# A change to a kernel

A Trainium2 kernel in raw Bass. Each change is traced through the code before it is run; then its result is given, and at the end why.

## The inputs

From the reference program:

~~~python
D_MODEL = 2048
BATCH = 1
SEQ = 256
DEPTH = 1
DILATED_GROUPS = ((128, 1), (512, 4), (2048, 16))
N_ATTN_GROUPS = len(DILATED_GROUPS)
HEADS_PER_GROUP = 4
HEAD_DIM = 128
N_ATTN_HEADS = N_ATTN_GROUPS * HEADS_PER_GROUP
QKV_W = N_ATTN_HEADS * HEAD_DIM
ATTN_OUT = HEADS_PER_GROUP * HEAD_DIM
REL_BUCKETS = 32
REL_MAX_DIST = 2048
D_INNER = 2 * D_MODEL
SSM_HEAD_DIM = 64
SSM_HEADS = D_INNER // SSM_HEAD_DIM
SSM_GROUPS = 8
HEADS_PER_SSM_GROUP = SSM_HEADS // SSM_GROUPS
D_STATE = 128
CONV_K = 4
CHUNK = 128
CONV_DIM = D_INNER + 2 * SSM_GROUPS * D_STATE
D_FF = ((8 * D_MODEL // 3 + 255) // 256) * 256
SPLITS = (QKV_W, QKV_W, QKV_W, D_INNER, CONV_DIM, SSM_HEADS, D_MODEL, D_MODEL)
N_IN = sum(SPLITS)
EPS = 1e-6
BRANCH_WIDTH = D_MODEL // 2
N_BRANCH = 3
PLE_DIM = 256
NORM_EPS = 1e-6
LRU_BLOCK = 64
LRU_BLOCKS = BRANCH_WIDTH // LRU_BLOCK
CONV_WIDTH = 4
LRU_C = 8.0
NSA_HEADS = BRANCH_WIDTH // HEAD_DIM
NSA_KV_HEADS = 2
CMP_BLOCK = 32
CMP_STRIDE = 16
def setup_inputs(seed=0):
    out = dict(first_inputs(seed))
    for name, value in second_inputs(seed + 1).items():
        if name != "x":
            out[name + "_2"] = value
    return out
def setup_inputs(seed=0):
    import zlib
    import numpy as np
    out = dict(_drawn_inputs(seed))
    spreads = {}
    factors = {'b_mod': 3.621,
     'conv_b': 8.0,
     'd_skip': 4.404,
     'ssm_norm_w': 3.161,
     'conv_b_2': 2.744,
     'lru_ba_2': 52.161,
     'lru_bx_2': 22.084,
     'cmp_pos_2': 8.0,
     'nsa_q_gain_2': 8.0,
     'nsa_k_gain_2': 8.0,
     'fox_q_gain_2': 8.0,
     'fox_k_gain_2': 8.0}
    for name, (base, spread) in spreads.items():
        noise = np.random.default_rng([zlib.crc32(name.encode()), seed]).standard_normal(out[name].shape)
        drawn = base * np.exp(spread * noise) if base else spread * noise
        out[name] = jnp.asarray(drawn.astype(out[name].dtype))
    for name, factor in factors.items():
        out[name] = (out[name] * factor).astype(out[name].dtype)
    return out
~~~

## The kernel

This version passes the check below. Parts that the changes do not touch are left out, as marked.

~~~python
from contextlib import ExitStack
import numpy as np
import concourse.bass as bass
from concourse import mybir
F32 = mybir.dt.float32
F32R = mybir.dt.float32r
ALU = mybir.AluOpType
ACT = mybir.ActivationFunctionType
AX = mybir.AxisListType
P = 128
S = 256
D = 2048
DT = D // P
EPS = 1e-6
# ... lines 15 to 28 left out
C0, E0 = {}, {}
_c = _e = 0
for _n, _k, _r in PHASES:
    C0[_n], E0[_n] = _c, _e
# ... lines 33 to 55 left out
def first_and_second_block(nc, w16, w11, wm, cst_d, onehot, xt, pt, wab, cw2, out):
    ctx = ExitStack()
    with ctx:
        BASE = 16512
        CSTB = BASE + 98304
        W = CSTB + 9216
        def sb(name, shape, offset, dt=F32):
            return nc.alloc_sbuf_tensor_at(name, shape, dt, offset=offset)
        def sem(name):
            return ctx.enter_context(nc.semaphore(name))
# ... lines 66 to 71 left out
        ones = sb("ones", [P, P], CSTB + 5376)
# ... lines 73 to 85 left out
        spl = sb("spl", [P, 8], CSTB + 7936)
        rstd = sb("rstd", [P, S], CSTB + 8192)
        def C(name, a=0, n=1):
            return cst[:, CO[name] + a:CO[name] + a + n]
        def Cd(name, a):
            return cst[:, CO[name] + a:CO[name] + a + 1]
        ident = C("ident", 0, 128)
# ... lines 93 to 147 left out
        xq = sb("xq", [P, 3, S], W + 24768)
# ... lines 149 to 157 left out
        root3 = sb("root3", [P, S], W + 12288)
# ... lines 159 to 161 left out
        R2 = W + 49152
        stat = sb("stat", [P, 6, S], R2)
        tm2 = sb("tm2", [P, 4, S], W + 98304)
        t3 = sb("t3", [P, 2, S], W + 102400)
        uc = sb("uc", [P, 8, S], R2 + 20480)
        gl = sb("gl", [P, 8, S], W + 16384)
        lw = sb("lw", [P, 4, S], R2 + 32768)
        lt = sb("lt", [P, 4, S], W + 8192)
        LR, LI = ([sb(f"{n}{i}", [P, 4, S], W + o + (24576 if i else 0)) for i in range(2)] for n, o in (("lr", 0), ("li", 4096)))
        la = sb("la", [P, 4, S], W + 98304)
        wabs = sb("wabs", [P, 4, 2, P], R2 + 36864)
        ub2 = sb("ub2", [P, 4, 259], W)
        lcon = sb("lcon", [P, 6, 8], CSTB + 7968)
        zf = sb("zf", [P, S], CSTB + 6272)
        gn = sb("gn", [P, 2, 24], CSTB + 7296)
        cn = sb("cn", [P, 2, 8], CSTB + 7488)
        sft = sb("sft", [P, 5, S], W + 4096)
        nk = sb("nk", [P, 20, S], R2)
# ... lines 180 to 187 left out
        kcs = sb("kcs", [P, 5, 30], R2 + 47232)
        hq_ = sb("hsq", [P, 2, 512], W)
        hr_, hv_, ht_, he_ = (sb(n, [P, 512], W + 4096 + 2048 * k) for k, n in enumerate(("hroot", "hval", "htmp", "hrec")))
# ... lines 191 to 202 left out
        pw = ctx.enter_context(nc.psum_tensor("pw", [P, 6, 512], F32))
# ... lines 204 to 214 left out
        evac = sem("evac")
# ... lines 216 to 233 left out
        rq, rm, rv, rs = sem("rms_squares"), sem("rms_sum"), sem("rms_recip"), sem("rms_root")
        acts_ok = sem("acts_ok")
        spx, spe = sem("sp_abs"), sem("sp_exp")
        tp_mm, tp_ev = sem("tp_mm"), sem("tp_ev")
        aL, aA, aX, aB, aT, aC, aO, aF = (sem("att_" + n) for n in (
# ... lines 239 to 257 left out
        accs_free, u_hi, u_lo, lead_q = sem("accs_free"), sem("unnormed_high"), sem("unnormed_low"), sem("lead_quarter")
# ... lines 259 to 261 left out
        uc_ok, wab_in, lru_mm, lru_g, lru_l, lru_e, lru_w, lru_q, lru_y = (sem("lru_" + n) for n in (
            "conv", "weights", "mm", "gates", "logs", "exps", "squares", "roots", "y"))
        lam_x = sem("lam")
        yb_ok = sem("yb_ok")
        zf_ok, gn_mm, gn_ok = sem("zf_ok"), sem("gn_mm"), sem("gn_ok")
# ... lines 267 to 272 stand in the diff
        e_sq, e_st, e_in = sem("squares"), sem("e_stored"), sem("e_loaded")
        SH0, _p = {}, 0
        for name, n in (("fi", 44), ("pg", 16)):
# ... lines 276 to 280 left out
        B2, _b = {}, 0
# ... lines 282 to 285 left out
        NSA_N = [0, 2, 4, 6, 12, 16]
        BATCH = [(kind, 4 * g, q) for g in range(2) for q in (1, 0) for kind in range(3)]
        BATCH += [(3, 4 * g, q) for g in range(2) for q in (1, 0)]
        NSA_B = 12
        RIDES = {b: [2 * b + 2, 2 * b + 3] for b in range(10)} | {10: [22], 11: [23]}
        RIDES |= {NSA_B + b: [4 * b + n for n in range(4)] for b in range(4)}
        CLOSED = [n for n, b in enumerate(BATCH) if b[0] >= 2]
# ... lines 293 to 320 left out
        def out_of(n):
            by_dve, count = FREED[n - 1]
            return (summed if by_dve else evac), count
# ... lines 324 to 407 left out
        def _(pe):
            def chunk(c, e, rhs, nk=16, start=True, stop=True, after=None):
                if start:
                    pe.wait_ge(*out_of(after or e - 1))
                pe.wait_ge(lo_done, c + 1)
                for k in range(nk):
                    x2 = rhs(k)
                    wh, wl = whi[:, c % 4, k, :], wlo[:, c % 4, k, :]
                    first, last = start and k == 0, stop and k == nk - 1
                    mm = product(acc_of(e), wh, wl, x2, first, last, WIDE[e])
                    if k == 7 or k == nk - 1:
                        mm.then_inc(used, 1)
# ... lines 420 to 432 left out
            def acts(k):
# ... lines 434 to 448 left out
            def leads(c, e, ready, hi, lo, n, rms, quarters_of=None):
                for i in range(4):
# ... lines 451 to 458 stand in the diff
                        pe.matmul(acc[:, 0:n], wh, hi(k), start=k == 0, stop=False, skip_group_check=True)
                        pe.matmul(acc[:, 0:S], wh, lo(k), start=False, stop=False, skip_group_check=True)
                        mm = pe.matmul(acc[:, 0:n], wl, hi(k), start=False, stop=k == 15, skip_group_check=True)
# ... lines 462 to 465 left out
            def triple(c, e, n, after):
                pe.wait_ge(*out_of(after))
# ... lines 468 to 765 left out
            leads(C0["lx"], E0["lx"], 16, lambda k: act_hi[:, k, :], lambda k: act_lo[:, k, :], S,
# ... lines 767 to 784 stand in the diff
                if n:
                    pe.wait_ge(hv, n)
                src = hq_[:, n % 2, :] if cols == 512 else kcs[:, 0, :]
                pe.matmul(pw[:, 5, 0:cols], ones[:, :], src, start=True, stop=True).then_inc(hm, 1)
            def transposes(srcs, n0):
                for n in range(len(srcs) // 2):
                    if n0 + n >= 2:
                        pe.wait_ge(tp_ev, n0 + n - 1)
                    for m in range(2):
                        for t in range(2):
                            mm = pe.transpose(pw[:, 2 + (n0 + n) % 2, (2 * m + t) * P:(2 * m + t + 1) * P],
                                              srcs[2 * n + m][:, t * P:(t + 1) * P], ident)
                    mm.then_inc(tp_mm, 1)
# ... lines 798 to 804 stand in the diff
                if c - 2 in NSA_N:
                    head_sum(NSA_N.index(c - 2))
            pe.wait_ge(kp_ok, 1)
            for j in range(8):
# ... lines 809 to 811 left out
                if j % 4 == 0:
                    pe.wait_ge(*out_of(e - 1))
# ... lines 814 to 821 left out
            pe.wait_ge(*out_of(E0["cmp"] + 2))
            pe.wait_ge(gn_ok, 1)
# ... lines 824 to 831 left out
            for x in range(2):
                for m in range(2):
# ... lines 834 to 841 stand in the diff
                if b in (0, NSA_B):
# ... lines 843 to 900 left out
            attention(0, NSA_B, "a")
            for c in range(8):
                chunk(C0["ng"] + c, E0["ng"] + c, acts)
# ... lines 904 to 909 stand in the diff
                    pe.wait_ge(*out_of(E0["fx"] + c))
                    transposes([fx[:, c - 2, :], fx[:, c - 1, :]], c // 2 - 1)
            attention(NSA_B, len(BATCH), "b")
# ... lines 913 to 924 left out
        def _(act):
            def hi(c):
                if c >= CHUNKS:
                    return
                act.wait_ge(raw_in[c % 4], c // 4 * 16 + 16)
                if c >= 4:
                    act.wait_ge(used, 2 * (c - 4) + 2)
                k = KFO if C0["fo"] <= c < C0["lx"] else 16
                act.activation(whi[:, c % 4, 0:k, :], raw[:, c % 4, 0:k, :], ACT.Copy).then_inc(hi_done, 1)
            def split_hi(c):
                hi(c + 1)
            def take(c, e, out, func=ACT.Copy, n=S, rows=P, **kw):
                act.wait_ge(used, 2 * (c + SHARED[e]) + 2)
                bank, half = REGION[e]
                act.activation(out, accp[0:rows, bank, half * S:half * S + n], func, **kw).then_inc(evac, 1)
# ... lines 940 to 947 stand in the diff
            act.activation(sqX[:, 8:16, :], xT[:, 8:16, :], ACT.Square).then_inc(e_sq, 1)
            for n in range(2):
                act.activation(nudge[:, n:n + 1], C("c", n, 1), ACT.Copy).then_inc(silu_d, 1)
            act.activation(nudge[:, 2:3], C("c"), ACT.Copy).then_inc(s0_ev, 1)
            def hi_quarter(n, src):
                act.wait_ge(quarter, n + 1)
                t = slice(4 * (n % 4), 4 * (n % 4) + 4)
                act.activation(act_hi[:, t, :], src[:, t, :] if src is not nx else nx[:, wide(n % 2, 4), :], ACT.Copy).then_inc(quarter_hi, 1)
# ... lines 956 to 1150 left out
            def unnormed(j):
                act.wait_ge(*out_of(E0["wo"] + j + 1))
                act.activation(sqw[:, j % 2, :], x1[:, j, :], ACT.Square)
                act.activation(uh2[j // 8][:, j % 8, 0:S], x1[:, j, :], ACT.Copy, scale=gain2[:, one(j)]).then_inc(u_hi, 1)
# ... lines 1155 to 1158 left out
            hi(C0["fi"] + 2)
            unnormed(15)
            warm_root()
# ... lines 1162 to 1173 stand in the diff
                if j % 2 == 0:
                    if j < 4:
                        shape(E0["fi"] + j, tf[:, j, :], ACT.Silu, bias=spl[:, 1 + j:2 + j])
                    else:
                        shape(E0["fi"] + j, tf[:, j % 4, :], ACT.Silu)
            def x1_tile(n):
                if n >= 4:
                    act.wait_ge(u_lo, 16 + n - 3)
                    act.wait_ge(x1f_st, 16 * (n - 3))
                act.dma_start(xr[:, n % 4, :], x1_d[:, wide(n, S)]).then_inc(x1_in[n % 4], 16)
            def out_tile(n):
                act.wait_ge(*out_of(E0["fo"] + n + 1))
                act.activation(act_hi[:, n, :], xr[:, n % 4, :], ACT.Copy, scale=lcon[:, n // 8, n % 8:n % 8 + 1]).then_inc(u_hi, 1)
# ... lines 1187 to 1197 left out
                        out_tile(n - 1)
            out_tile(15)
# ... lines 1200 to 1206 stand in the diff
                hi_quarter(n, accM)
                if n == 8:
                    hi(C0["lx"] + 6)
            hi(C0["lx"] + 7)
            def branch_take(ph, n):
                split_hi(C0["br" + ph] + n + 1)
                if n % 3 < 2:
                    m = n // 3 * 2 + n % 3
                    if m >= 4:
                        act.wait_ge(*out_of(E0["br" + ph] + (m - 4) // 2 * 4 + 2 + m % 2 + 1))
# ... lines 1217 to 1220 left out
                    take(C0["br" + ph] + n, E0["br" + ph] + n // 3 * 4 + n % 3, tm2[:, m % 4, :], ACT.Sigmoid,
                         bias=C("b2", B2["mg" + ph] + m))
            def gate_take(ph, t):
                split_hi(C0[ph] + t + 1)
                done = 8 if ph == "fg" else 0
                if t == 0:
                    act.wait_ge(*out_of(E0["brb" if ph == "fg" else "bra"] + 32))
                if t >= 4:
                    act.wait_ge(yb_ok, done + t - 3)
                take(C0[ph] + t, E0[ph] + t, tm2[:, t % 4, :], ACT.Silu, bias=C("b2", B2[ph] + t))
            act.wait_ge(pad_ok, 1)
# ... lines 1232 to 1290 stand in the diff
                    act.wait_ge(*out_of(E0["nq"] + c))
                    head_squares(NSA_N.index(c - 2), two(nk, c - 2))
# ... lines 1293 to 1307 left out
            act.activation(kcT[:, :], pw[:, 0, 0:30], ACT.Copy)
            act.activation(kcs[:, 0, :], pw[:, 0, 0:30], ACT.Square).then_inc(hq, 1)
# ... lines 1310 to 1317 stand in the diff
                    n = P * (q + 1) if kind else 15
                    l = (lg3 if kind == 3 else lg2)[:, b % 2]
                    act.wait_ge(aA, 8 + b + 1)
                    for r in range(4):
                        kw = {"accum_out": sums[:, b % 2, r:r + 1]} if kind else {}
                        ins = act.activation(l[:, r, 0:n], l[:, r, 0:n], ACT.Exp, bias=nmx[:, b % 2, r:r + 1], **kw)
                    ins.then_inc(aX, 1)
# ... lines 1325 to 1332 left out
                                   pw[0:rows, 2:4, :].rearrange("p b (r t n) -> p (b r) t n", r=2, t=2)[:, :, 0:k, :],
                                   ACT.Copy).then_inc(aC, 1)
# ... lines 1335 to 1347 stand in the diff
                if c >= 19 and c % 2:
# ... lines 1349 to 1375 left out
        def _(dve):
            def lo(c):
                if c >= CHUNKS:
                    return
                dve.wait_ge(hi_done, c + 1)
                k = KFO if C0["fo"] <= c < C0["lx"] else 16
                dve.tensor_tensor(wlo[:, c % 4, 0:k, :], raw[:, c % 4, 0:k, :],
                                  whi[:, c % 4, 0:k, :].bitcast(F32), ALU.subtract).then_inc(lo_done, 1)
            def split_lo(c):
                lo(c + 1)
# ... lines 1386 to 1388 left out
            def add_scaled(c, e, out, scale):
# ... lines 1390 to 1392 left out
                return dve.scalar_tensor_tensor(out, accp[:, e % 2, S:2 * S], scale, out, ALU.mult, ALU.add).then_inc(summed, 1)
# ... lines 1394 to 1402 left out
            def rms_root(n, ss, v, width, r=None, sems=None):
                r = rstd[:, :] if r is None else r
                sm, sv, sr, tmp, rec = sems
                dve.wait_ge(sm[0], sm[1])
                dve.tensor_scalar(v, ss, 1.0 / width, EPS, ALU.mult, ALU.add)
                dve.drain()
                dve.reciprocal(rec, v).then_inc(sv, 1)
                dve.wait_ge(sr[0], sr[1])
                newton(r, v, tmp)
# ... lines 1412 to 1422 stand in the diff
                acc = MACC[n]
                src = mod_slot(m)
                dve.wait_ge(*mod_landed(m))
                for k in range(4):
                    a = 4 * j + k
                    if a == 0:
                        ins = dve.tensor_scalar(acc[:, :], src[:, 0, :], cact[:, 0:1], None, ALU.mult)
                    else:
                        ins = dve.scalar_tensor_tensor(acc[:, :], src[:, k, :], cact[:, a:a + 1], acc[:, :], ALU.mult, ALU.add)
                    if k < 3:
                        dve.drain()
                ins.then_inc(mod_used, 1)
# ... lines 1435 to 1438 left out
            def mod_half(n):
                acc = macd[n % 2]
                for j in range(2):
                    src = mod_slot(4 * n + j)
                    dve.wait_ge(*mod_landed(4 * n + j))
                    for k in range(4):
# ... lines 1445 to 1447 left out
                        else:
                            ins = dve.scalar_tensor_tensor(acc[:, :], src[:, k, :], cact[:, a:a + 1], acc[:, :], ALU.mult, ALU.add)
                        if k < 3:
                            dve.drain()
                    ins.then_inc(mod_used_d, 1)
# ... lines 1453 to 1456 left out
            def mod_finish(n):
                dve.wait_ge(mod_mm, n + 1)
                b = MORDER[n]
                dve.tensor_tensor(modT[:, 4 * b:4 * b + 4], pw[:, 5, 0:4], C("bmod", 4 * b, 4), ALU.add).then_inc(mod_ok, 1)
            def ride(c):
                for m in MDVE.get(c, ()):
# ... lines 1463 to 1471 stand in the diff
                dve.reciprocal(s, s)
                dve.drain()
                dve.tensor_tensor(s, s, e, ALU.mult)
                dve.drain()
                dve.tensor_tensor(s2, s, s, ALU.mult)
                dve.drain()
                dve.tensor_scalar(e, s2, 1.0 / 15, None, ALU.mult)
                for d in (13, 11, 9, 7, 5, 3):
                    dve.drain()
                    dve.scalar_tensor_tensor(e, e, 1.0 / d, s2, ALU.add, ALU.mult)
                dve.drain()
                dve.scalar_tensor_tensor(e, e, 1.0, s, ALU.add, ALU.mult)
                dve.tensor_scalar(ax, x, 0.0, None, ALU.max)
# ... lines 1485 to 1490 stand in the diff
            for s_, n in ((post, 1), (cb_ev, 1), (xt_ev, 2), (y_ev, 1), (grp, 1)):
# ... lines 1492 to 1496 left out
            def modulate(m, src, gain, norm, sh, sc):
# ... lines 1498 to 1501 left out
                for k in range(4 * m, 4 * m + 4):
                    ins = dve.tensor_scalar(src[:, k, :], src[:, k, :], gain[:, k:k + 1], modT[:, sh + k:sh + k + 1],
                                            ALU.mult, ALU.add)
                ins.then_inc(quarter, 1)
# ... lines 1506 to 1717 left out
            dve.tensor_scalar(lcon[:, 0, :], C("lam", 0, 8), -1.0, None, ALU.mult)
# ... lines 1719 to 1724 stand in the diff
                dve.wait_ge(*out_of(E0["ga"] + m + 1))
# ... lines 1726 to 1731 left out
            for j in range(16):
# ... lines 1733 to 1738 left out
                if j:
                    ins = gate_a(j - 1)
            ins.then_inc(mg_ok, 1)
# ... lines 1742 to 1751 left out
            def unnormed_low(j):
                dve.wait_ge(u_hi, j + 1)
                dve.tensor_tensor(ssum[:, 0, :], ssum[:, 0, :], sqw[:, j % 2, :], ALU.add)
                return dve.scalar_tensor_tensor(ul2[j // 8][:, j % 8, :], x1[:, j, :], gain2[:, one(j)],
                                                uh2[j // 8][:, j % 8, 0:S].bitcast(F32), ALU.mult, ALU.subtract).then_inc(u_lo, 1)
# ... lines 1757 to 1774 left out
            unnormed_low(15)
# ... lines 1776 to 1786 stand in the diff
            wide_rstd = rstd[:, :].rearrange("p (a n) -> p a n", a=1).to_broadcast([P, 4, S])
            def normed_fi(m):
# ... lines 1789 to 1791 left out
                for k in range(4):
                    a = 4 * m + k
                    ins = dve.tensor_scalar(nx[:, t.start + k, :], nx[:, t.start + k, :], gain2[:, one(a)], modT[:, 48 + a:49 + a],
                                            ALU.mult, ALU.add)
                ins.then_inc(quarter, 1)
# ... lines 1797 to 1806 left out
            lo(C0["fi"] + 6)
# ... lines 1808 to 1813 stand in the diff
                dve.wait_ge(used, 2 * (C0["fi"] + j) + 2)
                dve.tensor_tensor(tf[:, j, :], a[:, 0:S], rstd[:, :], ALU.mult)
                dve.tensor_reduce(spl[:, 1 + j:2 + j], a[:, S:S + 2], AX.X, ALU.add).then_inc(summed, 1)
            dve.drain().then_inc(acts_ok, 1)
            def hidden(f):
                dve.wait_ge(shaped, SH0["fi"] + f + 1)
# ... lines 1820 to 1827 left out
                dve.drain()
# ... lines 1829 to 1836 stand in the diff
                    split_lo(c + 1)
# ... lines 1838 to 1844 left out
                if j % 2:
                    ins = hidden(j // 2)
                    if j == 2 * FF_T - 3:
                        ins.then_inc(hid_ok, 1)
# ... lines 1849 to 1853 left out
            def tile_low(n):
                dve.wait_ge(u_hi, 17 + n)
                dve.scalar_tensor_tensor(act_lo[:, n, :], xr[:, n % 4, :], lcon[:, n // 8, n % 8:n % 8 + 1],
                                         act_hi[:, n, :].bitcast(F32), ALU.mult, ALU.subtract).then_inc(u_lo, 1)
# ... lines 1858 to 1873 left out
                dve.scalar_tensor_tensor(ssum[:, 1:2, :], sqt, fin, ssum[:, 1:2, :], ALU.mult, ALU.add)
# ... lines 1875 to 1888 stand in the diff
            ins = dve.memset(ub2[:, :, 0:3], 0.0)
            dve.drain().then_inc(pad_ok, 1)
            def lead_out(j):
                dve.wait_ge(used, 2 * (C0["lx"] + j) + 2)
                u = ub2[:, j, 3:259]
                dve.tensor_tensor(u, acc_of(E0["lx"] + j)[:, 0:S], rstd[:, :], ALU.mult).then_inc(summed, 1)
                dve.drain()
                dve.tensor_scalar(u, u, Cd("b2", B2["lx"] + j), None, ALU.add)
            def joined(m):
                if m % 2:
                    dve.wait_ge(used, 2 * (C0["lx"] + 3) + m // 2 + 1)
# ... lines 1900 to 1925 left out
            def conv2(t):
                u, o = ub2[:, t % 4:t % 4 + 1, :], uc[:, one(t), :]
                dve.tensor_scalar(o, u[:, :, 0:S], Cd("cw2", t * 4), Cd("cb2", t), ALU.mult, ALU.add)
                for k in range(1, 4):
                    dve.drain()
                    ins = dve.scalar_tensor_tensor(o, u[:, :, k:k + S], Cd("cw2", t * 4 + k), o, ALU.mult, ALU.add)
# ... lines 1932 to 1973 stand in the diff
                    dve.wait_ge(*out_of(E0["lg"] + 4 * i + t + 1))
                    dve.tensor_tensor(g, g, lt[:, t, :], ALU.mult)
# ... lines 1976 to 1981 stand in the diff
                if n % 3 == 2:
                    for h in range(2):
# ... lines 1984 to 1986 left out
                        dve.wait_ge(*out_of(e - 1))
# ... lines 1988 to 1992 left out
                        if ph == "c":
                            dve.drain()
# ... lines 1995 to 2019 stand in the diff
                for x in range(2):
# ... lines 2021 to 2029 left out
            for c in range(2, 20):
                split_lo(C0["nq"] + c + 1)
                if c - 3 in NSA_N:
                    n = NSA_N.index(c - 3)
# ... lines 2034 to 2041 stand in the diff
                if c == 13:
# ... lines 2043 to 2046 left out
            for j in range(8):
                split_lo(C0["cmp"] + j + 1)
# ... lines 2049 to 2055 stand in the diff
                kind, h0, q = BATCH[b]
                n = P * (q + 1) if kind else 15
# ... lines 2058 to 2072 left out
            def att_scale(b):
# ... lines 2074 to 2090 left out
                for r in range(4):
                    ins = dve.tensor_scalar(l[:, r, :], l[:, r, :], r_[:, r:r + 1], None, ALU.mult)
                ins.then_inc(aB, 1)
            def att_moved(b):
# ... lines 2095 to 2098 left out
                dve.tensor_copy((fx if kind == 3 else nk)[:, h0:h0 + 4, q * P:(q + 1) * P],
                                pw[:, 4, :].rearrange("p (r n) -> p r n", r=4)).then_inc(aF, 1)
            def gated(ph, src, t):
                dve.wait_ge(*out_of(E0[ph] + t + 1))
# ... lines 2103 to 2106 left out
            def attention(b0, b1, ph):
# ... lines 2108 to 2116 left out
                        att_moved(b - 1)
                    branch_post(ph, rides[-1])
# ... lines 2119 to 2128 stand in the diff
            attention(NSA_B, len(BATCH), "b")
            for n in range(16, 24):
# ... lines 2131 to 2142 left out
            for j in range(16):
# ... lines 2144 to 2157 left out
                ins = pair(act_hi[:, j, :], act_lo[:, j, :], x2T[:, j, :])
                if j >= 14:
                    ins.then_inc(h_ok, 1)
            def finish(m):
                o = t3[:, m % 2, :]
                dve.scalar_tensor_tensor(o, eT[:, m, :], C("pleg", m), rstd[:, :], ALU.mult, ALU.mult)
                dve.wait_ge(shaped, SH0["pg"] + m + 1)
                dve.drain()
                dve.tensor_tensor(o, o, tm2[:, m % 4, :], ALU.mult)
                dve.drain()
                dve.tensor_tensor(x2T[:, m, :], x2T[:, m, :], o, ALU.add)
                if m % 4 == 3:
                    dve.drain().then_inc(out_ok, 1)
# ... lines 2171 to 2219 left out
    b2 = f("b_in_2")[0]
# ... lines 2221 to 2238 left out
    chunks += [tiles(w2[:, o2["lx"]]), tiles(w2[:, o2["lg"]]),
               tiles(gates(w2)), tiles(w2[:, o2["q"]]), tiles(w2[:, o2["kv"]]), hidden, merged(0),
               tiles(w2[:, o2["ng"]]), tiles(w2[:, o2["fx"]]), merged(1),
               tiles(w2[:, o2["fg"]]), merged(2),
               tiles(f("w_out_2")[0]),
               tiles(f("w_ple_gate_2")[0])]
# ... lines 2245 to 2266 left out
    put("b2", per_tile(np.concatenate(order)))
    put("cw2", f("conv_w_2")[0].reshape(4, 8, P).transpose(2, 1, 0).reshape(P, 32))
    put("cb2", per_tile(f("conv_b_2")[0]))
    put("ba", per_tile(f("lru_ba_2")[0]))
    put("bx", per_tile(f("lru_bx_2")[0]))
# ... lines 2272 to 2283 left out
    wab = np.zeros((P, 8, 2, P), np.float32)
# ... lines 2285 to 2306 left out
~~~

## The check

Each version is built for the chip and then run in the instruction-level simulator with its race detector on. The run must end, and the outputs must be finite and agree with the reference within bounds. A version can fail by a data race, a semaphore race, a deadlock, NaN or inf, wrong values, a read of memory that it has not written, or a refusal by the build. The simulator fills memory that was never written with NaN and refuses most reads of bytes that still belong to an earlier tile.

## Change 1, to the kernel above

~~~diff
--- before.py
+++ after.py
@@ -267,6 +267,7 @@
         kp_ok, cw2_in, kc_mm, kc_ev = sem("kp_ok"), sem("cw2_in"), sem("kc_mm"), sem("kc_ev")
         hq, hm, hv, hr = sem("head_squares"), sem("head_sum"), sem("head_recip"), sem("head_root")
         hn_ok = sem("head_normed")
+        ln_ok = sem("logs_taken")
         hct_mm, hct_ev = sem("hidden_turned"), sem("hidden_moved")
         tm_free = sem("tm_free")
         p_ok, p_land, h_ok = sem("p_ok"), sem("p_land"), sem("h_ok")
@@ -451,8 +452,8 @@
                     acc = acc_of(e + i)
                     pe.wait_ge(lo_done, c + i + 1)
                     for k in range(16):
-                        if i == 0 and k in (0, 15):
-                            pe.wait_ge(u_lo, ready + (16 if k else 15))
+                        if i == 0 and k in (0, 14, 15):
+                            pe.wait_ge(u_lo, ready + (k + 1 if k else 14))
                         if i == 0 and k == 12:
                             rms()
                         wh, wl = whi[:, (c + i) % 4, k, :], wlo[:, (c + i) % 4, k, :]
@@ -767,18 +768,18 @@
                   lambda: rms_summed(3, 2 * S), quarters_of=3)
             triple(C0["lx"] + 4, E0["lx"] + 4, 2, E0["lx"])
             chunk(C0["lx"] + 7, E0["lx"] + 7, acts, after=E0["lx"] + 5)
-            for i in range(2):
-                chunk(C0["lg"] + 4 * i, E0["lg"] + 4 * i, acts)
-                pe.wait_ge(uc_ok, 1)
-                pe.wait_ge(wab_in, 16 * (i + 1))
-                if i:
-                    pe.wait_ge(lru_g, i)
-                for t in range(4):
-                    for w in range(2):
-                        mm = pe.matmul(pw[:, t, w * S:(w + 1) * S], wabs[:, t, w, :], uc[:, 4 * i + t, :], start=True, stop=True)
-                mm.then_inc(lru_mm, 1)
-                for j in range(1, 4):
-                    chunk(C0["lg"] + 4 * i + j, E0["lg"] + 4 * i + j, acts)
+            for j in range(8):
+                chunk(C0["lg"] + j, E0["lg"] + j, acts)
+                if j in (1, 5):
+                    i = j // 4
+                    pe.wait_ge(uc_ok, i + 1)
+                    pe.wait_ge(wab_in, 16 * (i + 1))
+                    if i:
+                        pe.wait_ge(lru_g, i)
+                    for t in range(4):
+                        for w in range(2):
+                            mm = pe.matmul(pw[:, t, w * S:(w + 1) * S], wabs[:, t, w, :], uc[:, 4 * i + t, :], start=True, stop=True)
+                    mm.then_inc(lru_mm, 1)
             chunk(C0["bf"], E0["bf"], acts)
             def head_sum(n, cols=512):
                 pe.wait_ge(hq, n + 1)
@@ -798,7 +799,7 @@
             for c in range(20):
                 chunk(C0["nq"] + c, E0["nq"] + c, acts)
                 if c == 4:
-                    pe.wait_ge(zf_ok, 2)
+                    pe.wait_ge(zf_ok, 1)
                     for t in range(2):
                         mm = pe.transpose(pw[:, 4, t * P:(t + 1) * P], zf[:, t * P:(t + 1) * P], ident)
                     mm.then_inc(gn_mm, 1)
@@ -834,8 +835,8 @@
                     mm = pe.matmul(pw[0:15, 1, x * P:(x + 1) * P], hc[:, 1, m, 15 * x:15 * x + 15], cw2s[:, 1, m, :], start=m == 0, stop=m == 1)
             mm.then_inc(kc_mm, 1)
             transposes([nk[:, n, :] for n in (14, 15, 18, 19)], 6)
+            head_sum(6, 30)
             branch_chunk("a", 1)
-            head_sum(6, 30)
             def att_logits(b):
                 kind, h0, q = BATCH[b]
                 n = P * (q + 1) if kind else 15
@@ -904,6 +905,12 @@
             for c in range(25):
                 if c < 24:
                     chunk(C0["fx"] + c, E0["fx"] + c, acts)
+                if c == 1:
+                    pe.wait_ge(zf_ok, 2)
+                    pe.wait_ge(aF, 8 + sum(x < NSA_B for x in CLOSED))
+                    for t in range(2):
+                        mm = pe.transpose(pw[:, 4, t * P:(t + 1) * P], zf[:, t * P:(t + 1) * P], ident)
+                    mm.then_inc(gn_mm, 1)
                 if 2 <= c < 18 and c % 2 == 0:
                     head_sum(6 + c // 2)
                 if c >= 18 and c % 2 == 0:
@@ -940,8 +947,19 @@
             def root(n, o, v):
                 act.wait_ge(rv, n)
                 act.activation(o, v, ACT.Sqrt).then_inc(rs, 1)
+            LN = {"n": 0}
+            def inverse_root(o, v, t, scale=1.0, bias=None):
+                kw = {} if bias is None else {"bias": bias}
+                LN["n"] += 1
+                act.activation(t, v, ACT.Ln, scale=scale, **kw).then_inc(ln_ok, 1)
+                return LN["n"], lambda: act.activation(o, t, ACT.Exp, scale=-0.5)
+            def log_root(n, o, v, t):
+                act.wait_ge(rv, n)
+                count, finish = inverse_root(o, v, t)
+                act.wait_ge(ln_ok, count)
+                finish().then_inc(rs, 1)
             def warm_root():
-                act.activation(spl[:, 0:1], C("ident"), ACT.Sqrt)
+                act.activation(spl[:, 0:1], ones[:, 0:1], ACT.Ln)
             act.wait_ge(cst_in, 16)
             act.activation(cact[:, :], C("c", 0, 16), ACT.Silu).then_inc(cact_ok, 1)
             act.wait_ge(x_in, 16)
@@ -1162,12 +1180,10 @@
             act.wait_ge(x1_ok, 1)
             act.dma_start(x1_d, x1[:, :, :].rearrange("p k n -> p (k n)")).then_inc(x1_st, 16)
             hi(C0["fi"] + 3)
-            root(2, rstd[:, :], xq[:, 0, :])
+            log_root(2, rstd[:, :], xq[:, 1, :], xq[:, 0, :])
             for n in range(4, 8):
-                if n < 7:
-                    hi(C0["fi"] + n)
+                hi(C0["fi"] + n)
                 hi_quarter(n, nx)
-            hi(C0["fi"] + 7)
             for j in range(2 * FF_T):
                 if j >= 6:
                     split_hi(C0["fi"] + j + 1)
@@ -1200,7 +1216,7 @@
             hi(C0["lx"] + 2)
             warm_root()
             hi(C0["lx"] + 3)
-            root(3, rstd[:, :], stat[:, 2, :])
+            log_root(3, rstd[:, :], stat[:, 1, :], stat[:, 2, :])
             hi(C0["lx"] + 4)
             hi(C0["lx"] + 5)
             for n in range(8, 12):
@@ -1232,59 +1248,59 @@
             act.dma_start(wabs[:, :, :, :], wab[:, 0:4]).then_inc(wab_in, 16)
             for j in range(4, 8):
                 if j >= 6:
-                    split_hi(C0["lx"] + j + 1)
+                    hi(C0["lg"] + j - 6)
                 act.wait_ge(post, j - 2)
                 take(C0["lx"] + j, E0["lx"] + j, ub2[:, j % 4, 3:259], ACT.Identity, bias=Cd("b2", B2["lx"] + j))
                 if j == 6:
-                    root(4, root3[:, :], stat[:, 3, :])
-            for i in range(2):
+                    log_root(4, root3[:, :], stat[:, 0, :], stat[:, 3, :])
+            for j in range(8):
+                i = j // 4
                 lr, li = LR[i], LI[i]
-                for j in range(4):
-                    c, e = C0["lg"] + 4 * i + j, E0["lg"] + 4 * i + j
-                    if i == 0 or j:
-                        hi(c + (2 if j < 3 else 3))
-                    if j == 2:
-                        hi(c + 3)
-                    if j == 1:
-                        act.wait_ge(lru_l, i + 1)
-                        if i:
-                            act.wait_ge(lru_y, 1)
-                        act.activation(lt[:, :, :], lr[:, :, :], ACT.Tanh)
-                        act.activation(la[:, :, :], lr[:, :, :], ACT.Exp, scale=-1.0).then_inc(lru_e, 1)
-                    take(c, e, gl[:, 4 * i + j, :], ACT.Silu, bias=C("b2", B2["lg"] + 4 * i + j))
-                    if j == 0:
-                        act.wait_ge(lru_mm, i + 1)
-                        if not i:
-                            act.dma_start(wabs[:, :, :, :], wab[:, 4:8]).then_inc(wab_in, 16)
-                        for t in range(4):
-                            act.activation(lr[:, t, :], pw[:, t, 0:S], ACT.Sigmoid, bias=C("ba", 4 * i + t))
-                            ins = act.activation(li[:, t, :], pw[:, t, S:2 * S], ACT.Sigmoid, bias=C("bx", 4 * i + t))
-                        ins.then_inc(lru_g, 1)
-                    if j == 3:
-                        act.wait_ge(lru_w, i + 1)
-                        act.activation(lw[:, :, :], lw[:, :, :], ACT.Sqrt).then_inc(lru_q, 1)
+                c, e = C0["lg"] + j, E0["lg"] + j
+                hi(c + 2)
+                if j % 4 == 2:
+                    act.wait_ge(lru_g, i + 1)
+                    if i:
+                        act.wait_ge(lru_y, 1)
+                    for t in range(4):
+                        act.activation(lt[:, t, :], lr[:, t, :], ACT.Tanh, scale=lcon[:, 5, 4 * i + t:4 * i + t + 1])
+                    for t in range(4):
+                        ins = act.activation(la[:, t, :], lr[:, t, :], ACT.Exp, scale=lcon[:, 4, 4 * i + t:4 * i + t + 1])
+                    ins.then_inc(lru_e, 1)
+                take(c, e, gl[:, j, :], ACT.Silu, bias=C("b2", B2["lg"] + j))
+                if j % 4 == 1:
+                    act.wait_ge(lru_mm, i + 1)
+                    if not i:
+                        act.dma_start(wabs[:, :, :, :], wab[:, 4:8]).then_inc(wab_in, 16)
+                    for t in range(4):
+                        act.activation(lr[:, t, :], pw[:, t, 0:S], ACT.Sigmoid, bias=C("ba", 4 * i + t))
+                        ins = act.activation(li[:, t, :], pw[:, t, S:2 * S], ACT.Sigmoid, bias=C("bx", 4 * i + t))
+                    ins.then_inc(lru_g, 1)
+                if j % 4 == 3:
+                    act.wait_ge(lru_w, i + 1)
+                    act.activation(lw[:, :, :], lw[:, :, :], ACT.Sqrt).then_inc(lru_q, 1)
             c, e = C0["bf"], E0["bf"]
             take(c, e, zf[:, :], ACT.Identity, bias=C("b2", B2["bf"]))
-            split_hi(c + 2)
-            act.wait_ge(spx, 2)
-            act.activation(sft[32:40, 1, :], sft[32:40, 0, :], ACT.Exp, scale=-1.0).then_inc(spe, 1)
+            hi(C0["nq"] + 1)
             act.wait_ge(*out_of(E0["bf"] + 1))
             act.activation(zf[0:24, :], zf[0:24, :], ACT.Sigmoid).then_inc(zf_ok, 1)
             def head_squares(n, src):
                 if n >= 2:
                     act.wait_ge(hm, n - 1)
                 act.activation(hq_[:, n % 2, :], src, ACT.Square).then_inc(hq, 1)
-            def head_root(n, o, v):
-                act.wait_ge(hv, n + 1)
+            def head_root(n, o, v, t, cols):
+                act.wait_ge(hm, n + 1)
                 if n:
                     act.wait_ge(hn_ok, n)
-                act.activation(o, v, ACT.Sqrt).then_inc(hr, 1)
+                count, finish = inverse_root(o, pw[:, 5, 0:cols], t, 1.0 / P, spl[:, 7:8])
+                act.activation(v, pw[:, 5, 0:cols], ACT.Identity, scale=1.0 / P, bias=spl[:, 7:8]).then_inc(hv, 1)
+                act.wait_ge(ln_ok, count)
+                finish().then_inc(hr, 1)
             two = lambda t, n: t[:, n:n + 2, :].rearrange("p k n -> p (k n)")
             for c in range(20):
-                if c:
-                    split_hi(C0["nq"] + c + 1)
+                hi(C0["nq"] + c + 2)
                 if c - 3 in NSA_N:
-                    head_root(NSA_N.index(c - 3), hr_[:, :], he_[:, :])
+                    head_root(NSA_N.index(c - 3), hr_[:, :], hv_[:, :], he_[:, :], 512)
                 if c - 2 in NSA_N:
                     if c == 2:
                         act.wait_ge(lru_y, 2)
@@ -1310,8 +1326,8 @@
             act.activation(vcn[:, :, :].rearrange("p a n -> p (a n)"), pw[0:15, 1, 0:256], ACT.Copy).then_inc(kc_ev, 1)
             for n in range(2):
                 copy_out(6 + n, vn2[:, :, 2 * n:2 * n + 2, :])
+            head_root(6, kcs[:, 1, :], kcs[:, 3, :], kcs[:, 2, :], 30)
             branch_take("a", 1)
-            head_root(6, kcs[:, 1, :], kcs[:, 2, :])
             def attention(b0, b1, ph):
                 for b in range(b0, b1):
                     kind, h0, q = BATCH[b]
@@ -1335,13 +1351,16 @@
             attention(0, NSA_B, "a")
             for t in range(8):
                 gate_take("ng", t)
+                if t == 2:
+                    act.wait_ge(spx, 2)
+                    act.activation(sft[32:40, 1, :], sft[32:40, 0, :], ACT.Exp, scale=-1.0).then_inc(spe, 1)
             split_hi(C0["fx"] + 1)
             act.wait_ge(yb_ok, 8)
             for c in range(25):
                 if 0 < c < 24:
                     split_hi(C0["fx"] + c + 1)
                 if 3 <= c < 19 and c % 2:
-                    head_root(7 + (c - 3) // 2, hr_[:, :], he_[:, :])
+                    head_root(7 + (c - 3) // 2, hr_[:, :], hv_[:, :], he_[:, :], 512)
                 if 2 <= c < 18 and c % 2 == 0:
                     act.wait_ge(*out_of(E0["fx"] + c))
                     head_squares(6 + c // 2, two(fx, c - 2))
@@ -1412,11 +1431,9 @@
             def newton(r, v, tmp):
                 dve.tensor_tensor(tmp, r, r, ALU.mult)
                 dve.drain()
-                dve.tensor_tensor(tmp, tmp, v, ALU.mult)
-                dve.drain()
-                dve.tensor_scalar(tmp, tmp, -0.5, 1.5, ALU.mult, ALU.add)
-                dve.drain()
-                dve.tensor_tensor(r, r, tmp, ALU.mult)
+                dve.scalar_tensor_tensor(tmp, tmp, -0.5, v, ALU.mult, ALU.mult)
+                dve.drain()
+                dve.scalar_tensor_tensor(r, tmp, 1.5, r, ALU.add, ALU.mult)
                 dve.drain()
             def mod_piece(m):
                 n, j = m // 4, m % 4
@@ -1463,9 +1480,12 @@
                     mod_piece(m)
                 if c in MDONE:
                     mod_finish(MDONE[c])
-            def softplus(x, t, o, n, x_ok=None):
+            def softplus(x, t, o, n, x_ok=None, cut=None):
                 ax, e, s, s2 = t
-                dve.scalar_tensor_tensor(ax, x, -1.0, x, ALU.mult, ALU.max).then_inc(x_ok or spx, 1)
+                if cut is not False:
+                    dve.scalar_tensor_tensor(ax, x, -1.0, x, ALU.mult, ALU.max).then_inc(x_ok or spx, 1)
+                if cut:
+                    return
                 dve.wait_ge(spe, n)
                 dve.tensor_scalar(s, e, 2.0, None, ALU.add)
                 dve.drain()
@@ -1485,6 +1505,7 @@
                 dve.drain()
                 dve.scalar_tensor_tensor(o, e, 2.0, ax, ALU.mult, ALU.add)
                 dve.drain()
+            dve.memset(spl[:, 7:8], EPS)
             dve.memset(ones[:, :], 1.0).then_inc(ones_ok, 1)
             dve.memset(cz[:, :, :], 0.0)
             dve.drain()
@@ -1719,6 +1740,8 @@
             dve.drain()
             softplus(lcon[:, 0, :], [lcon[:, k, :] for k in (1, 2, 3, 4)], lcon[:, 5, :], 3, lam_x)
             dve.tensor_scalar(lcon[:, 5, :], lcon[:, 5, :], 8.0, None, ALU.mult)
+            dve.drain()
+            dve.tensor_scalar(lcon[:, 4, :], lcon[:, 5, :], -1.0, None, ALU.mult)
             for c in range(4):
                 split_lo(C0["ap"] + c + 1)
             def gate_a(m):
@@ -1776,11 +1799,9 @@
             dve.drain().then_inc(rq, 1)
             dve.drain().then_inc(x1_ok, 1)
             lo(C0["fi"] + 2)
-            v, tmp, rec = xq[:, 1, :], xq[:, 2, :], xq[:, 0, :]
+            v, tmp = xq[:, 1, :], xq[:, 2, :]
             dve.wait_ge(rm, 2)
-            dve.tensor_scalar(v, pw[:, 4, 0:S], 1.0 / D, EPS, ALU.mult, ALU.add)
-            dve.drain()
-            dve.reciprocal(rec, v).then_inc(rv, 1)
+            dve.tensor_scalar(v, pw[:, 4, 0:S], 1.0 / D, EPS, ALU.mult, ALU.add).then_inc(rv, 1)
             lo(C0["fi"] + 3)
             dve.wait_ge(rs, 2)
             newton(rstd[:, :], v, tmp)
@@ -1808,6 +1829,7 @@
             normed_fi(2)
             low_fi(2)
             normed_fi(3)
+            lo(C0["fi"] + 7)
             low_fi(3)
             for j in range(4):
                 a = acc_of(E0["fi"] + j)
@@ -1829,8 +1851,6 @@
                 return dve.tensor_tensor(hid_lo[:, f, :], o, hid_hi[:, f, :].bitcast(F32), ALU.subtract)
             for j in range(2 * FF_T):
                 c, e = C0["fi"] + j, E0["fi"] + j
-                if j == 2:
-                    lo(C0["fi"] + 7)
                 if j == 24:
                     dve.wait_ge(x1_st, 16)
                 if j >= 6:
@@ -1875,14 +1895,12 @@
             dve.drain().then_inc(rq, 1)
             tile_low(15)
             lo(C0["lx"] + 2)
-            v3, w, rec, rec3, tmp = (stat[:, k, :] for k in range(5))
+            v3, w, tmp = (stat[:, k, :] for k in (0, 1, 4))
             dve.wait_ge(rm, 3)
             dve.tensor_scalar(v3, pw[:, 4, 0:S], 1.0 / D, EPS, ALU.mult, ALU.add)
             dve.tensor_scalar(w, pw[:, 4, S:2 * S], 1.0 / D, None, ALU.mult)
             dve.drain()
-            dve.scalar_tensor_tensor(w, v3, EPS, w, ALU.mult, ALU.add)
-            dve.drain()
-            dve.reciprocal(rec, w).then_inc(rv, 1)
+            dve.scalar_tensor_tensor(w, v3, EPS, w, ALU.mult, ALU.add).then_inc(rv, 2)
             lo(C0["lx"] + 3)
             dve.wait_ge(rs, 3)
             newton(rstd[:, :], w, tmp)
@@ -1932,42 +1950,33 @@
                 ins.then_inc(post, 1)
             dve.drain()
             for j in range(8):
-                if j == 4:
-                    dve.reciprocal(rec3, v3).then_inc(rv, 1)
-                if j >= 6:
-                    split_lo(C0["lx"] + j + 1)
+                if j >= 3:
+                    lo(C0["lg"] + j - 3 if j < 6 else C0["lg"] + 3) if j < 7 else None
                 if j >= 4:
                     dve.wait_ge(*out_of(E0["lx"] + j + 1))
                 conv2(j)
-            dve.drain().then_inc(uc_ok, 1)
-            split_lo(C0["lg"] + 1)
+                if j in (3, 7):
+                    dve.drain().then_inc(uc_ok, 1)
+            lo(C0["lg"] + 4)
             for i in range(2):
-                lr, li = LR[i], LI[i]
+                li = LI[i]
+                dve.wait_ge(lru_g, i + 1)
+                dve.tensor_tensor(li[:, :, :], li[:, :, :], uc[:, 4 * i:4 * i + 4, :], ALU.mult)
+                lo(C0["lg"] + 5 + 4 * i)
                 if i == 0:
                     dve.wait_ge(rs, 4)
                     newton(root3[:, :], v3, tmp)
-                dve.wait_ge(lru_g, i + 1)
-                for t in range(4):
-                    dve.tensor_scalar(lr[:, t, :], lr[:, t, :], lcon[:, 5, 4 * i + t:4 * i + t + 1], None, ALU.mult)
-                dve.drain().then_inc(lru_l, 1)
-                split_lo(C0["lg"] + 4 * i + 2)
                 dve.wait_ge(lru_e, i + 1)
-                dve.tensor_scalar(lw[:, :, :], lt[:, :, :], 1.0, None, ALU.add)
-                dve.drain()
-                split_lo(C0["lg"] + 4 * i + 3)
-                dve.reciprocal(lw[:, 0:2, :], lw[:, 0:2, :])
-                split_lo(C0["lg"] + 4 * i + 4)
-                dve.reciprocal(lw[:, 2:4, :], lw[:, 2:4, :])
-                dve.drain()
-                dve.scalar_tensor_tensor(lw[:, :, :], lt[:, :, :], 2.0, lw[:, :, :], ALU.mult, ALU.mult).then_inc(lru_w, 1)
-                dve.tensor_tensor(li[:, :, :], li[:, :, :], uc[:, 4 * i:4 * i + 4, :], ALU.mult)
+                dve.tensor_tensor(lw[:, :, :], la[:, :, :], la[:, :, :], ALU.mult)
+                dve.drain()
+                dve.scalar_tensor_tensor(lw[:, :, :], lw[:, :, :], 1.0, lt[:, :, :], ALU.add, ALU.mult).then_inc(lru_w, 1)
+                lo(C0["lg"] + 6 + 4 * i)
                 dve.wait_ge(lru_q, i + 1)
-                dve.drain()
                 dve.tensor_tensor(lw[:, :, :], lw[:, :, :], li[:, :, :], ALU.mult)
                 dve.drain()
                 for t in range(4):
                     dve.tensor_tensor_scan(lt[:, t, :], la[:, t, :], lw[:, t, :], 0.0, ALU.mult, ALU.add)
-                split_lo(C0["lg"] + 4 * i + 5)
+                lo(C0["lg"] + 7 + 4 * i)
                 dve.drain()
                 for t in range(4):
                     g = gl[:, 4 * i + t, :]
@@ -1976,6 +1985,8 @@
                     dve.drain()
                     ins = pair(yb_hi[:, 4 * i + t, :], yb_lo[:, 4 * i + t, :], g)
                 ins.then_inc(lru_y, 1)
+                if i == 0:
+                    lo(C0["lg"] + 8)
             dve.drain().then_inc(acts_ok, 1)
             def branch_post(ph, n):
                 split_lo(C0["br" + ph] + n + 1)
@@ -1995,25 +2006,15 @@
                             ins = pair(m2_hi[:, m, :], m2_lo[:, m, :], o)
                             if m == 14:
                                 ins.then_inc(m2_ok, 1)
-            split_lo(C0["nq"] + 1)
-            dve.wait_ge(*out_of(E0["bf"] + 1))
             f = slice(32, 40)
-            dve.tensor_scalar(zf[f, :], zf[f, :], -1.0, None, ALU.mult)
-            dve.drain()
-            softplus(zf[f, :], [sft[f, k, :] for k in (0, 1, 2, 3)], sft[f, 4, :], 4)
-            dve.tensor_scalar(sft[f, 4, :], sft[f, 4, :], -1.0, None, ALU.mult)
-            dve.memset(sft[f, 0, :], 1.0)
-            dve.drain()
-            dve.tensor_tensor_scan(zf[f, :], sft[f, 0, :], sft[f, 4, :], 0.0, ALU.mult, ALU.add)
             dve.tensor_scalar(nudge[:, :], cst[:, CO["ident"] + 32:CO["ident"] + 40], -1.0, None, ALU.mult)
-            dve.drain().then_inc(zf_ok, 1)
-            split_lo(C0["nq"] + 2)
+            lo(C0["nq"] + 3)
             dve.tensor_scalar(C("gnq"), C("gnq"), ATT_SCALE, None, ALU.mult)
             dve.tensor_scalar(C("gfq"), C("gfq"), ATT_SCALE, None, ALU.mult)
             dve.drain()
             def head_norm(n, tiles, gain):
-                rms_root(None, pw[:, 5, 0:512], hv_[:, :], P, hr_[:, :],
-                         sems=((hm, n + 1), hv, (hr, n + 1), ht_[:, :], he_[:, :]))
+                dve.wait_ge(hr, n + 1)
+                newton(hr_[:, :], hv_[:, :], ht_[:, :])
                 ins = dve.scalar_tensor_tensor(tiles, tiles, gain, hr_[:, :], ALU.mult, ALU.mult)
                 dve.drain().then_inc(hn_ok, 1)
             def block_tokens():
@@ -2034,8 +2035,7 @@
                     head_norm(n, two(nk, c - 3), C("gnq") if n < 4 else C("gnk"))
                 if c == 5:
                     dve.wait_ge(gn_mm, 1)
-                    dve.tensor_copy(gn[:, :, :], pw[:, 4, 0:S].rearrange("p (t n) -> p t n", t=2)[:, :, 0:24])
-                    dve.tensor_copy(cn[:, :, :], pw[:, 4, 0:S].rearrange("p (t n) -> p t n", t=2)[:, :, 32:40]).then_inc(gn_ok, 1)
+                    dve.tensor_copy(gn[:, :, :], pw[:, 4, 0:S].rearrange("p (t n) -> p t n", t=2)[:, :, 0:24]).then_inc(gn_ok, 1)
                 if c == 12:
                     dve.wait_ge(*out_of(E0["nq"] + 12))
                     block_tokens()
@@ -2049,7 +2049,8 @@
             branch_post("a", 0)
             branch_post("a", 1)
             dve.wait_ge(kc_ev, 1)
-            rms_root(None, pw[:, 5, 0:30], kcs[:, 3, :], P, kcs[:, 1, :], sems=((hm, 7), hv, (hr, 7), kcs[:, 4, :], kcs[:, 2, :]))
+            dve.wait_ge(hr, 7)
+            newton(kcs[:, 1, :], kcs[:, 3, :], kcs[:, 4, :])
             dve.scalar_tensor_tensor(kcT[:, :], kcT[:, :], C("gnk"), kcs[:, 1, :], ALU.mult, ALU.mult)
             dve.drain().then_inc(hn_ok, 1)
             def att_bias(b):
@@ -2119,10 +2120,26 @@
                 att_moved(b1 - 1)
             attention(0, NSA_B, "a")
             for t in range(8):
-                split_lo(C0["ng"] + t + 1)
+                if t != 3:
+                    split_lo(C0["ng"] + t + 1)
+                if t == 2:
+                    dve.tensor_scalar(zf[f, :], zf[f, :], -1.0, None, ALU.mult)
+                    dve.drain()
+                    softplus(zf[f, :], [sft[f, k, :] for k in (0, 1, 2, 3)], sft[f, 4, :], 4, cut=True)
                 gated("ng", nk, t)
+                if t == 2:
+                    split_lo(C0["ng"] + t + 2)
+                    softplus(zf[f, :], [sft[f, k, :] for k in (0, 1, 2, 3)], sft[f, 4, :], 4, cut=False)
+                    dve.tensor_scalar(sft[f, 4, :], sft[f, 4, :], -1.0, None, ALU.mult)
+                    dve.memset(sft[f, 0, :], 1.0)
+                    dve.drain()
+                    dve.tensor_tensor_scan(zf[f, :], sft[f, 0, :], sft[f, 4, :], 0.0, ALU.mult, ALU.add)
+                    dve.drain().then_inc(zf_ok, 1)
             for c in range(24):
                 split_lo(C0["fx"] + c + 1)
+                if c == 3:
+                    dve.wait_ge(gn_mm, 2)
+                    dve.tensor_copy(cn[:, :, :], pw[:, 4, 0:S].rearrange("p (t n) -> p t n", t=2)[:, :, 32:40]).then_inc(gn_ok, 1)
                 if 3 <= c < 19 and c % 2:
                     n = (c - 3) // 2
                     head_norm(7 + n, two(fx, 2 * n), C("gfq") if n < 4 else C("gfk"))
~~~

### Trace

1. Hunks in order.
- `ln_ok` is added.
- `leads` waits on `u_lo` at k 0, 14 and 15.
- The PE `lg` loop is flattened. Gate matmuls move after chunk 1 and 5 with `uc_ok >= i + 1`, PSUM `pw` banks 0-3.
- `zf_ok` 1 gates the first transpose, and a second transpose joins `fx` at c == 1 (bank 4).
- `head_sum(6, 30)` moves before `branch_chunk("a", 1)`.
- ACT gains `inverse_root` and `log_root` (Ln, then Exp at scale -0.5), and `warm_root` uses Ln.
- ACT `fi`, `lg`, `bf`, `nq` prefetch orders change. Tanh/Exp take `lcon` scales.
- `head_root` reads `pw[:, 5]` and writes `hv_`, `he_`, `hr_`.
- The forget-gate softplus (`sft`, `zf` rows 32-39) moves to the `ng` phase.
- DVE `newton` is fused, `softplus` gets `cut`, `spl[:, 7:8]` holds EPS, `lcon[:, 4]` is written, `rv` gets +2.
- DVE `uc_ok` is incremented after conv2(3) and conv2(7). The LRU arithmetic changes. `cn` is copied at `fx` c == 3.

2. LRU arithmetic. The old form is 2t/(1+t) with t = tanh(x), equal to 1 - exp(-2x). The new form is (la*la + 1)*lt = (1+e^-2x)*tanh(x), also 1 - e^-2x. Scales are `lcon[:, 5]` = 8*softplus and `lcon[:, 4]` = its negative, written after a drain and after softplus has finished with slot 4 as `s2`. Out tiles use only `lcon` slots 0 and 1. The values agree.

3. `newton`. tmp = r*r, then tmp*(-0.5)*v, then (tmp+1.5)*r. This is the old result, with a drain between each dependent pair. Exp(-0.5 ln v) is 1/sqrt(v), which is what `r` was before the step.

4. `rv` counts. Before, roots 2, 3 and 4 waited 2, 3, 4 with one increment each. Now 2 stays, and `.then_inc(rv, 2)` goes from 2 to 4, serving both `log_root(3)` and `log_root(4)`. `v3` was written earlier on DVE, with a drain before `w`. Root 4 uses `stat[:, 0]` as source and `stat[:, 3]` as Ln output. `tmp` is `stat[:, 4]`. These stay apart.

5. Do the `lg` prefetches deadlock? DVE trips: j=3 `lo(lg+0)`, j=4 `lo(lg+1)`, j=5 `lo(lg+2)`, j=6 `lo(lg+3)`, j=7 none, then `lo(lg+4)`. ACT makes `hi(lg+0)` at lx j=6, `hi(lg+1)` at lx j=7, `hi(lg+2)` at lg j=0, `hi(lg+3)` at lg j=1. ACT at lx j=7 waits `post >= 5`. With ub2 slot reuse, j=4 waits 2, which fits conv2(0) given one earlier count; so 5 means conv2(3). DVE reaches conv2(3) after `lo(lg+0)` only. The chain moves. Later, `lo(lg+7)` in i=0 needs ACT lg j=5, which needs chunk lg+4, whose `lo` is done. `lo(lg+9)` needs ACT j=7's `hi`, which precedes the `lru_w` wait. `lo(lg+11)` = nq+2 needs ACT nq c=0, reached after the bf take. No cycle.

6. Does the split `uc_ok` keep the memory safe? Old: one increment after all eight `conv2`. New: `if j in (3, 7): dve.drain().then_inc(uc_ok, 1)`. For `uc` itself, group 0 reads `uc[:, 0..3]`, complete at the first count. The single old wait, however, also covered other buffers. Addresses: `ub2` is `[P, 4, 259]` at W, so bytes W to W+4144. `LR[0]` is `W + 0`, bytes W to W+4096, and `LI[0]` is W+4096 to W+8192. So `lr0` lies on `ub2`, and `li0` touches its last 48 bytes.

7. Who writes `lr0`? ACT at lg j=1, after `act.wait_ge(lru_mm, 1)`: `act.activation(lr[:, t, :], pw[:, t, 0:S], ACT.Sigmoid...)`. Who reads `ub2` late? DVE `conv2(4)` to `conv2(7)`: `u = ub2[:, t % 4:t % 4 + 1, :]`. Conv2(7) reads slot 3, W+3108 to W+4144, which meets `lr0[3]` (W+3072 to W+4096) and the start of `li0`.

8. Is there another edge from conv2(7) to that write? PE `lru_mm` 1 follows chunks lg+0 and lg+1, with `uc_ok >= 1`, `wab_in >= 16`. Chunk lg+1 waits `lo_done` for lg+1, given at DVE j=4 before conv2(4). Its accumulator wait, `out_of(e - 1)`, is for an entry that ACT frees. ACT's own waits are `post >= 5` (conv2(3)), `used`, `raw_in`, and `rv >= 4`, which is older. `hi(lg+3)` waits `used` for lx+7 and raw slot lg+3, whose previous user is lx+7. None comes from conv2(4) or later.

9. Could timing hide it? DVE j=6 calls `lo(lg+3)`, which waits for `hi(lg+3)`, issued by ACT at lg j=1. Conv2(6) and conv2(7) therefore begin after ACT has entered the very trip that writes `lr0`. What remains for ACT is the take of lg+1 and `lru_mm`; what remains for DVE is a 2048-element subtract and eight dependent ops. The two spans lie side by side. The Trainium skill's architecture page says engines run in parallel and are ordered only by semaphores, so nothing keeps them apart.

10. Correction check on `uc_ok` before: in the old code PE waited `uc_ok >= 1` after conv2(7), so `lru_mm` carried the `ub2` release to ACT. That edge is exactly what the split removed for group 0. For group 1, `LR[1]` is at W+24576, clear of `ub2`.

11. Softplus move. `sft` is W+4096 to W+9216, over `hr_`, `hv_`, `ht_`. PE at fx c=1 waits `zf_ok` 2, posted after the scan and a drain; `head_sum(7)` comes after, and ACT's `head_root` 7 waits `hm >= 8`. Closed. ACT Exp waits `spx` 2, and DVE waits `spe` 4. The attention buffers that may share W are in omitted lines.

12. `head_root`: DVE's `newton` waits `hr`, posted after the in-order `hv` write. PE's next sum waits `hv >= n`, and `hv` is posted after the Ln read of bank 5 on the same FIFO queue. Closed. `gn_ok`'s second count has no visible second wait.

13. Weighing. The arithmetic holds and no deadlock shows. The first fault met is the unordered pair: ACT writing `lr0`/`li0` against DVE reading `ub2` in conv2(4..7). It should be reported as a race before any value comparison.

Verdict before the run: it fails with a data race (chance of passing: 7 in 100).

### Result

The version failed with a data race.

~~~text
RaceCondition: Single-core race (core 0)
WRITE(lr0_141) without proper synchronization with prior op READ(ub2_147) which is DVE instruction #1905, but this WRITE is only synchronized with DVE instructions through #1904.
Prior Instruction I-32601 : DVE TensorScalarPtr wait:S[evac]>=141 out=[dt.float32@uc_137_set+1024:[[2048, 128], [1, 256]]] in=[dt.float32@ub2_147_set:[[1036, 128], [1, 256]], dt.float32@cst_53_set+619:[[1339, 128], [1, 1]], dt.float32@cst_53_set+639:[[1339, 128], [1, 1]]] op0=AluOpType.mult reverse0=False op1=AluOpType.add reverse1=False apply_transpose=False is_tensor_scalar_addr=False is_scalar_tensor_tensor=False is_tensor_tensor_scan=False negate_second_output=False 
Current Instruction I-27502 : ACT Activation out=[dt.float32@lr0_141_set:[[1024, 128], [1, 256]]] in=[dt.float32@pw_set:[[3072, 128], [1, 256]], dt.float32@cst_53_set+643:[[1339, 128], [1, 1]], 1, 0] func=ActivationFunctionType.Sigmoid 
~~~

## Trying a fix

Steps 6 to 8 found this: the Sigmoid write of `lr0_141` (I-27502) is unordered against the `ub2_147` read of `conv2(4)`, DVE #1905. ACT must wait for the second `uc_ok`, which covers all `conv2` reads; a PE wait would delay the early gate matmuls.

~~~diff
--- before.py
+++ after.py
@@ -1271,4 +1271,5 @@
                 if j % 4 == 1:
                     act.wait_ge(lru_mm, i + 1)
+                    act.wait_ge(uc_ok, 2)
                     if not i:
                         act.dma_start(wabs[:, :, :, :], wab[:, 4:8]).then_inc(wab_in, 16)
~~~

The second `uc_ok` follows the drain after `conv2(7)`, so both `lr0` and the overlapping start of `li0` become safe. The wait closes no cycle: `hi(C0["lg"] + 3)`, which DVE needs at j = 6, is issued earlier in the same ACT trip, and `lo(C0["lg"] + 4)` follows the increment. The remaining risk is a second fault in the moved softplus, the moved transpose or the new roots, whose buffers partly rest on omitted lines. Chance of passing: 80 in 100.

The patched version passed the check.

The run confirms that the race is gone and that no other fault shows in the simulator; the patched version was not run on a chip. The wait cures the fault by ordering every `conv2` read before the first `lr0` write. It gives up the overlap of group 0's gate sigmoids with the late `conv2` calls, while PE's early gate matmuls stay. A PE wait for `uc_ok` 2 before group 0 would also serve, but would lose those too. No hunk was proven alone.

## Why change 1 failed

The deciding rule comes from the code's addresses and waits: a semaphore count covers only the work that precedes its increment, so bytes shared by two buffers need a wait that reaches the last access to the old one when another engine writes the new one. In the passing kernel the single late `uc_ok`, posted after all eight `conv2` calls, protected these bytes. The architecture page calls unsynced concurrent access to the same memory a real hazard, so a chip could convolve sigmoid values. That is not run.

The trace in hindsight. The forecast was right. Steps 6 to 8 decided it and hold: the aliased addresses, then the absence of any edge from `conv2(4)` onward to ACT's first `lr0` write. Step 8 on the accumulator wait, step 4 on other uses of `stat`, and step 11 on attention buffers rest partly on left-out lines. The patched version keeps the `rv`, prefetch, softplus and `head_root` changes, so its pass settles the doubts on steps 4 and 11 for the simulator, for the hunks taken together. The race message settles the one on step 8: no wait orders the write after DVE instruction #1905.

To carry over. When one late semaphore increment is split into earlier ones, list every buffer whose release it carried, including inputs of the finished work whose bytes alias a later output, and find for each an ordering that still covers its last access.
